# A change to a kernel

A Trainium2 kernel in raw Bass. Each change is traced through the code before it is run; then its result is given, and at the end why.

## The inputs

From the reference program:

~~~python
D_MODEL = 2048
BATCH = 1
SEQ = 256
DEPTH = 1
PLE_DIM = 256
MIX_WIDTH = D_MODEL
HG_KEY = 128
HG_VAL = 128
HG_WIDTH = MIX_WIDTH // 2
HG_HEADS = HG_WIDTH // HG_KEY
ATT_HEAD_DIM = 128
ATT_WIDTH = MIX_WIDTH - HG_WIDTH
ATT_HEADS = ATT_WIDTH // ATT_HEAD_DIM
DILATED_BRANCHES = ((128, 1), (512, 4), (2048, 16))
ATT_BLOCK = 128
CHUNK = 64
D_FF = 5632
CONV_WIDTH = 3
EPS = 1e-6
IN_SIZES = (HG_WIDTH, HG_WIDTH, HG_WIDTH, HG_WIDTH, ATT_WIDTH, ATT_WIDTH, ATT_WIDTH)
IN_COLS = sum(IN_SIZES)
MEM_LEN = 256
HEAD_DIM = 128
N_CONV_GROUPS = 4
CONV_W = N_CONV_GROUPS * HEAD_DIM
CONV_K = 31
N_FOX_HEADS = 8
FOX_W = N_FOX_HEADS * HEAD_DIM
N_MEM_HEADS = 4
MEM_W = N_MEM_HEADS * HEAD_DIM
MIX_W = CONV_W + FOX_W + MEM_W
Q_BLOCK = 128
FORGET_BIAS_INIT = 2.0
D_IN = 3 * CONV_W + 4 * FOX_W + N_FOX_HEADS + 2 * MEM_W
_drawn_inputs = setup_inputs
def setup_inputs(seed=0):
    out = dict(first_inputs(seed))
    for name, value in second_inputs(seed + 1).items():
        if name != "x":
            out[name + "_2"] = value
    return out
def setup_inputs(seed=0):
    import zlib
    import numpy as np
    out = dict(_drawn_inputs(seed))
    spreads = {}
    factors = {'conv_b': 3.489,
     'mem_2': 3.391,
     'norm_g_2': 4.972,
     'mem_norm_g_2': 8.0,
     'b_f_2': 64.0,
     'conv_b_2': 39.043,
     'conv_ln_g_2': 42.152,
     'conv_ln_b_2': 171.871,
     'w_mem_kv_2': 3.228}
    for name, (base, spread) in spreads.items():
        noise = np.random.default_rng([zlib.crc32(name.encode()), seed]).standard_normal(out[name].shape)
        drawn = base * np.exp(spread * noise) if base else spread * noise
        out[name] = __import__('jax').numpy.asarray(drawn.astype(out[name].dtype))
    for name, factor in factors.items():
        out[name] = (out[name] * factor).astype(out[name].dtype)
    return out
~~~

## The kernel

This version passes the check below. Parts that the changes do not touch are left out, as marked.

~~~python
from contextlib import ExitStack
import numpy as np
import concourse.bass as bass
from concourse import mybir
F32 = mybir.dt.float32
F32R = mybir.dt.float32r
BF16 = mybir.dt.bfloat16
U8 = mybir.dt.uint8
ALU = mybir.AluOpType
ACT = mybir.ActivationFunctionType
AX_X = mybir.AxisListType.X
P = 128
T = 256
D = 2048
KT = D // P
HEADS = 8
# ... lines 17 to 22 left out
BW = KT * P
NS = 4
EPS = 1e-6
SCALE = float(P) ** -0.5
LEVELS = 8
PARTS = 3
FOX_ROWS = 2 * PARTS * HEADS
QUARTERS = 4
# ... lines 31 to 38 stand in the diff
G_PG, U_PG = 234, 184
G_CONV, U_CONV = 250, 200
G_FOX, U_FOX = 258, 208
G_MEM, U_MEM = 290, 240
G_CG, U_CG = 298, 248
G_PW = 302
G_OUT2, U_OUT2 = 303, 252
N_BLOCKS = 319
# ... lines 47 to 57 left out
class Chain:
# ... lines 59 to 67 left out
    def leave(self, n):
        assert self.j == self.per, f"{self.sem}: {self.j} steps in the loop's body, {self.per} stated"
        self.base, self.j = self.start + n * self.per, 0
def build(nc, a, out):
    with ExitStack() as ctx:
# ... lines 73 to 75 left out
        def sb(name, shape, dt=F32):
            size = int(np.prod(shape[1:])) * mybir.dt.size(dt)
# ... lines 78 to 95 left out
        mkv = sb("mkv", [P, HEADS, T])
# ... lines 97 to 112 left out
        act_a = sb("act_a", [P, KT, 2 * T], F32R)
        big_at = at[0]
        big = sb("big", [P, FT, 2 * T], F32R)
        KB = 1024
# ... lines 117 to 120 left out
        xs_mix = big[:, 0:KT, :]
        xs_mem = big[:, KT:2 * KT, :]
# ... lines 123 to 141 left out
        iT = work1("iT", [P, T])
        vtok = work1("vtok", [P, 2, P])
        aqT = work1("aqT", [P, T])
        akT = work1("akT", [P, T])
        avT = work1("avT", [P, T])
        avtok = work1("avtok", [P, 2, P])
        hfx = work0("hfx", [P, T])
        hqx = work0("hqx", [P, T])
        hgx = work0("hgx", [P, T])
# ... lines 151 to 159 left out
        mixed = over("mixed", big_at, 64 * KB, [P, KT, T])
# ... lines 161 to 213 left out
        ps = ctx.enter_context(nc.psum_tensor("ps", [P, 2, 2 * T], F32))
# ... lines 215 to 249 left out
        def step(name, n):
            kind, before = steps[name]
            return s(kind), n + before
        w_landed = [sem(f"w_landed{i}") for i in range(NS)]
        w_hi, w_lo, w_used = sem("w_hi"), sem("w_lo"), sem("w_used")
        part_made, small_ready, out_free = sem("part_made"), sem("small_ready"), sem("out_free")
# ... lines 256 to 259 left out
        def output_made(eng, g, o, last, before):
            eng.wait_ge(*((w_used, g + 1) if o == last else (part_made, before + o + 1)))
# ... lines 262 to 276 left out
        def _(sp):
            def load(g, source, slot):
                if not (isinstance(g, int) and g < NS):
                    sp.wait_ge(w_used, g - (NS - 1))
# ... lines 281 to 289 left out
            def constant(dst, name, done="consts_in"):
                full = tuple(slice(None) for _ in dst.shape)
                sp.dma_start(dst[full], a[name]).then_inc(s(done), 16)
            for c in range(QUARTERS):
                part = cells_of(c)
                for g in range(2):
                    sp.dma_start(stage[:, g, part], a["w_a"][g][:, part])\
                        .then_inc(s(f"w_in{c}") if c < QUARTERS - 1 else w_landed[g], 16)
# ... lines 298 to 321 left out
            sp.wait_ge(w_used, G_DOWN)
# ... lines 323 to 335 left out
        def _(act):
            chain = Chain(act, scalar_step)
            link = chain.link
            def hi(start, i, per, j, cells=KT):
                slot = (start + j) % NS
                act.wait_ge(w_landed[slot], i * (16 * per // NS) + 16 * ((start + j) // NS + 1))
                act.activation(whi[:, slot, 0:cells * P], stage[:, slot, 0:cells * P], ACT.Copy).then_inc(w_hi, 1)
            def evac(u, b, ahead=0):
                act.wait_ge(w_used, u + ahead + 1)
                act.wait_ge(out_free, u + 1)
                act.activation(small[:, b, :], ps[:, b, T:2 * T], ACT.Copy).then_inc(small_ready, 1)
# ... lines 347 to 356 left out
            def split_hi(dst, src, done, scale=1.0):
                act.activation(dst, src, ACT.Copy, scale=scale).then_inc(step(done, 0)[0] if done in steps else s(done), 1)
            for c in range(QUARTERS):
                act.dma_start(x_in[:, x_part(c)], a["xT"][:, x_part(c)]).then_inc(s(f"x_in{c}"), 16)
            act.wait_ge(out_free, 2)
            act.activation(dummy[:, 1:2], dummy[:, 0:1], ACT.Copy).then_inc(small_ready, 2)
            ln_ahead()
            for c in range(QUARTERS):
                act.wait_ge(s(f"x_in{c}"), 16)
                act.activation(squares[:, quarter(c), :], h[:, quarter(c), :], ACT.Square).then_inc(step("x_squared", 0)[0], 1)
                act.wait_ge(s("xg"), (c + 1) * KT // QUARTERS)
# ... lines 368 to 381 left out
            def attention_out(n):
                wait(act, "att_out", n + 1)
                act.activation(xs_mix[:, bass.ds(HEADS + n, 1), 0:T], ps_b.unsqueeze(1), ACT.Copy).then_inc(s("att_hi"), 1)
            def recurrence_out(n):
                wait(act, "o_done", n + 1)
                act.activation(xs_mix[:, bass.ds(n, 1), 0:T], osb[:, :].unsqueeze(1), ACT.Copy).then_inc(s("o_hi"), 1)
# ... lines 388 to 390 left out
            def turned(dst, ready, done, i):
                wait(act, ready, i + 1)
                act.activation(dst[:, :, :], ps_t[:, 0:T].rearrange("p (a b) -> p a b", a=2), ACT.Copy).then_inc(s(done), 1)
# ... lines 394 to 403 left out
            def first_head():
                tanh(ef, hfx, "hf_lin", "hf_tanh", 0, scale=0.5)
                tanh(eq, hqx, "hq_lin", "hq_tanh", 0)
                evac(U_MIX + 3, 1)
                hi(G_MIX, 0, 8, 6)
                evac(U_MIX + 4, 0)
                hi(G_MIX, 0, 8, 7)
                evac(U_MIX + 5, 1)
                hi(G_MIX, 0, 8, 8)
                turned(vtok, "i_turned", "vtok_ready", 0)
                evac(U_MIX + 6, 0)
                hi(G_MIX, 0, 8, 9)
                attention_exp(0)
                tanh(eg, hgx, "hg_lin", "hg_tanh", 0)
                turned(avtok, "av_turned", "avtok_ready", 0)
            def second_head():
                start, u = G_MIX - 1, U_MIX + 7
                evac(u, 1)
                hi(start, 1, 8, 3)
                tanh(ef, hfx, "hf_lin", "hf_tanh", 1, scale=0.5)
# ... lines 424 to 426 left out
                tanh(eq, hqx, "hq_lin", "hq_tanh", 1)
# ... lines 428 to 441 left out
                recurrence_out(0)
                evac(u + 5, 0)
                hi(start, 1, 8, 8)
                attention_exp(1)
                cross(1)
                evac(u + 6, 1)
                hi(start, 1, 8, 9)
                tanh(eg, hgx, "hg_lin", "hg_tanh", 1)
# ... lines 450 to 480 stand in the diff
                if memory:
# ... lines 482 to 510 stand in the diff
                act.wait_ge(*step("h1_made", c + 1))
                for k in range(KT)[quarter(c)]:
# ... lines 513 to 532 stand in the diff
                act.wait_ge(s("up_ready"), block + 1)
                act.activation(cy[:, b, :], upb[:, b, 2:T + 2], ACT.Identity, scale=w[0], bias=w[1])\
                   .then_inc(s("tap_made"), 1)
            def split_gated(pair):
                act.wait_ge(s("gv_done"), pair + 1)
                act.activation(big[:, bass.ds(pair, 1), 0:T], cy[:, 1:2, :], ACT.Copy).then_inc(s("xs_g_hi"), 1)
            def mlp_pairs(i, first=False, last=False):
                for q in range(2):
                    u = U_UP + 4 * i + 2 * q
                    pair = 2 * i + q
                    if first and not q:
                        hi(G_UP, 0, 4, 3)
                        for n, bank in enumerate(wide_banks):
                            act.wait_ge(w_used, u + n + 1)
                            act.wait_ge(out_free, u + n + 1)
# ... lines 548 to 570 left out
            with act.Fori(0, FT // 2 - 2) as n:
# ... lines 572 to 575 left out
            def down_pair(i, last=False):
                for j in range(8):
                    if j % 4 == 3:
                        act.wait_ge(w_used, G_DOWN + 8 * i + j + 1)
                        act.wait_ge(out_free, U_DOWN + 2 * i + j // 4 + 1)
                        act.activation(small[:, j // 4, :], ps[:, j // 4, T:2 * T], ACT.Copy).then_inc(small_ready, 1)
                    if last and j == 7:
                        ln_ahead()
                        act.wait_ge(out_free, U_DOWN + KT + 2)
# ... lines 585 to 587 left out
            with act.Fori(0, KT // 2 - 1) as i:
# ... lines 589 to 617 left out
            def gate_blocks(i, first=False):
                for j in range(4):
# ... lines 620 to 622 left out
                    act.wait_ge(out_free, U_PG + k + 3)
# ... lines 624 to 651 left out
            def fox_out(n):
                wait(act, "fo_done", n + 1)
                act.activation(xs_y[:, bass.ds(GROUPS + n, 1), 0:T], fo[:, :].unsqueeze(1), ACT.Copy).then_inc(s("fo_hi"), 1)
# ... lines 655 to 755 left out
            act.wait_ge(w_used, N_BLOCKS)
# ... lines 757 to 759 left out
        def _(dve):
            chain = Chain(dve, vector_step)
            link = chain.link
            def lo(start, i, per, j, cells=KT):
                dve.wait_ge(w_hi, i * per + (start + j + 1))
                slot = (start + j) % NS
                part = slice(0, cells * P)
                dve.tensor_tensor(wlo[:, slot, part], stage[:, slot, part], whi[:, slot, part].bitcast(F32),
                                  ALU.subtract).then_inc(w_lo, 1)
            def add(u, b, dst=None):
                dve.wait_ge(small_ready, u + 1)
                dve.tensor_tensor(tmp[:, b, :] if dst is None else dst, ps[:, b, 0:T], small[:, b, :],
                                  ALU.add).then_inc(out_free, 1)
            def scaled(u, b, dst, done, by=None, factor=None):
                dve.wait_ge(out_free, u + 3)
                by = rstd[:, :] if by is None else by
                if factor is None:
                    dve.tensor_tensor(dst, tmp[:, b, :], by, ALU.mult).then_inc(s(done), 1)
                else:
                    dve.scalar_tensor_tensor(out=dst, in0=tmp[:, b, :], scalar=factor, in1=by,
                                             op0=ALU.mult, op1=ALU.mult).then_inc(s(done), 1)
# ... lines 781 to 784 left out
            dve.memset(dummy[:, :], 0.0).then_inc(out_free, 2)
            dve.memset(warm[:, :], 0.0).then_inc(out_free, 2)
            def split_x(c):
                dve.wait_ge(s("xg"), (c + 1) * KT // QUARTERS)
# ... lines 789 to 802 left out
            middle, half, ex = cols[:, 16:24], cols[:, 24:32], cols[:, 8:16]
# ... lines 804 to 815 left out
            def mem_lo(half):
                for k in range(half * KT // 2, (half + 1) * KT // 2):
                    dve.wait_ge(*step("xs_mem_hi", k + 1))
                    dve.scalar_tensor_tensor(out=xs_mem[:, k, T:2 * T], in0=mem_raw[:, k, :],
                                             scalar=column("mem_norm_g_2", k), in1=xs_mem[:, k, 0:T].bitcast(F32),
                                             op0=ALU.mult, op1=ALU.subtract).then_inc(s("xs_mem"), 1)
# ... lines 822 to 831 left out
            def attention_split(n):
                wait(dve, "att_hi", n + 1)
                dve.tensor_tensor(xs_mix[:, bass.ds(HEADS + n, 1), T:2 * T], ps_b.unsqueeze(1),
                                  xs_mix[:, bass.ds(HEADS + n, 1), 0:T].bitcast(F32), ALU.subtract).then_inc(s("att_split"), 1)
# ... lines 836 to 838 left out
            def recurrence_split(n):
                wait(dve, "o_hi", n + 1)
                dve.tensor_tensor(xs_mix[:, bass.ds(n, 1), T:2 * T], osb[:, :].unsqueeze(1),
                                  xs_mix[:, bass.ds(n, 1), 0:T].bitcast(F32), ALU.subtract).then_inc(s("mix_done"), 1)
            diag = sT[:, :].rearrange("p (c t) -> p c t", c=3)[:, 0:3:2, :]
            def place_levels(i, levels):
                for n in levels:
# ... lines 846 to 850 left out
                    if n == 0:
                        dst, made = diag, made.rearrange("p (c t) -> p c t", c=2)
                    else:
                        m = 2 ** (n - 1)
                        dst, mask = odd(diag, m), odd(mask, m)
                        made = made[:, 0:P].rearrange("p (c b m) -> p c b m", c=2, m=m)
                    dve.copy_predicated(dst, mask, made).then_inc(s("lev_used"), 1)
# ... lines 858 to 887 left out
            def first_head():
                u = U_MIX
                dve.tensor_tensor(hfx[:, :], first_outputs[0], rstd[:, :], ALU.mult).then_inc(s("hf_lin"), 1)
                dve.scalar_tensor_tensor(out=hqx[:, :], in0=first_outputs[1], scalar=0.5, in1=rstd[:, :],
                                         op0=ALU.mult, op1=ALU.mult).then_inc(s("hq_lin"), 1)
                scaled(u + 2, 0, iT[:, :], "i_ready")
                decay_made(0)
                dve.wait_ge(s("hq_lin"), 1)
                query_made(0)
                add(u + 3, 1)
                lo(G_MIX, 0, 8, 6)
                scaled(u + 3, 1, aqT[:, :], "aq_ready", factor=SCALE)
                dve.wait_ge(s("i_ready"), 1)
                add(u + 4, 0)
                lo(G_MIX, 0, 8, 7)
                scaled(u + 4, 0, akT[:, :], "ak_ready")
                dve.wait_ge(s("aq_ready"), 1)
                add(u + 5, 1)
                lo(G_MIX, 0, 8, 8)
                scaled(u + 5, 1, avT[:, :], "av_ready")
                dve.wait_ge(s("ak_ready"), 1)
                add(u + 6, 0)
                scaled(u + 6, 0, hgx[:, :], "hg_lin", factor=0.5)
                attention_max(0)
                lo(G_MIX, 0, 8, 9)
                attention_weights(0)
                gate_made(0)
            def second_head():
                start, u = G_MIX - 1, U_MIX + 7
                add(u, 1)
                scaled(u, 1, hfx[:, :], "hf_lin")
# ... lines 919 to 921 left out
                scaled(u + 1, 0, hqx[:, :], "hq_lin", factor=0.5)
# ... lines 923 to 928 left out
                scaled(u + 2, 1, iT[:, :], "i_ready")
# ... lines 930 to 933 left out
                scaled(u + 3, 0, aqT[:, :], "aq_ready", factor=SCALE)
# ... lines 935 to 938 left out
                scaled(u + 4, 1, akT[:, :], "ak_ready")
# ... lines 940 to 942 left out
                scaled(u + 5, 0, avT[:, :], "av_ready")
                recurrence_split(0)
                place_levels(1, range(4))
                attention_max(1)
                place_levels(1, range(4, LEVELS))
                add(u + 6, 1)
                scaled(u + 6, 1, hgx[:, :], "hg_lin", factor=0.5)
                lo(start, 1, 8, 9)
# ... lines 951 to 1015 stand in the diff
            by_norm = rstd[:, :].unsqueeze(1).to_broadcast([P, KT // QUARTERS, T])
            def scaled_by_norm(t, c):
                link(dve.tensor_tensor(t[:, quarter(c), :], t[:, quarter(c), :], by_norm, ALU.mult))
            def residual(t, c, name):
                dve.tensor_tensor(h[:, quarter(c), :], h[:, quarter(c), :], t[:, quarter(c), :], ALU.add).then_inc(step(name, 0)[0], 1)
            def h1_made(c):
                scaled_by_norm(mixed, c)
                residual(mixed, c, "h1_made")
            def split_h1(c):
                for k in range(KT)[quarter(c)]:
                    dve.wait_ge(*step("xs_u_hi", k + 1))
                    dve.scalar_tensor_tensor(out=act_a[:, k, T:2 * T], in0=h[:, k, :], scalar=column("ln_ffn_pre", k),
# ... lines 1028 to 1047 stand in the diff
                dve.wait_ge(s("tap_made"), block + 1)
                link(dve.scalar_tensor_tensor(out=cy[:, b, :], in0=upb[:, b, 1:T + 1], scalar=w[1], in1=cy[:, b, :],
                                              op0=ALU.mult, op1=ALU.add))
                dve.scalar_tensor_tensor(out=cy[:, b, :], in0=upb[:, b, 0:T], scalar=w[0], in1=cy[:, b, :],
                                         op0=ALU.mult, op1=ALU.add).then_inc(s(done), 1)
            def gate(pair):
                conv(2 * pair + 1, 1, "val_conv")
                dve.wait_ge(s("gelu_done"), pair + 1)
                dve.wait_ge(s("val_conv"), pair + 1)
                dve.tensor_tensor(cy[:, 1, :], cy[:, 1, :], gl[:, :], ALU.mult).then_inc(s("gv_done"), 1)
            def split_gated(pair):
                dve.wait_ge(s("xs_g_hi"), pair + 1)
                dve.tensor_tensor(big[:, bass.ds(pair, 1), T:2 * T], cy[:, 1:2, :],
                                  big[:, bass.ds(pair, 1), 0:T].bitcast(F32), ALU.subtract).then_inc(s("xs_g"), 1)
            def mlp_pairs(i, first=False, last=False):
                for q in range(2):
                    u = U_UP + 4 * i + 2 * q
                    pair = 2 * i + q
                    if first and not q:
                        for n, bank in enumerate(wide_banks):
                            dve.wait_ge(small_ready, u + n + 1)
                            dve.tensor_tensor(first_up[:, n, :], bank[:, 0:T], small[:, n, :], ALU.add).then_inc(out_free, 1)
# ... lines 1070 to 1089 left out
            with dve.Fori(0, FT // 2 - 2) as n:
                chain.enter(n, 4)
                mlp_pairs(n + 1)
                chain.leave(FT // 2 - 2)
# ... lines 1094 to 1096 left out
            def down_pair(i, last=False):
                for j in range(8):
                    if j % 4 == 3:
                        add(U_DOWN + 2 * i + j // 4, j // 4, dst=y[:, bass.ds(2 * i + j // 4, 1), :].squeeze(1))
                    if not (last and j >= 6):
                        lo(G_DOWN, i, 8, j + 3, KT if last and j + 3 >= 8 else DOWN_CELLS)
            with dve.Fori(0, KT // 2 - 1) as i:
# ... lines 1104 to 1205 left out
            def fox_split(n):
                wait(dve, "fo_hi", n + 1)
                dve.tensor_tensor(xs_y[:, bass.ds(GROUPS + n, 1), T:2 * T], fo[:, :].unsqueeze(1),
                                  xs_y[:, bass.ds(GROUPS + n, 1), 0:T].bitcast(F32), ALU.subtract).then_inc(s("fo_split"), 1)
# ... lines 1210 to 1320 left out
            def out2(i, j, ahead):
# ... lines 1322 to 1325 left out
                dve.wait_ge(out_free, u + 3)
# ... lines 1327 to 1343 left out
        def _(pool):
            chain = Chain(pool, pool_step)
            link = chain.link
            def halve(t, n, dst, done):
# ... lines 1348 to 1350 left out
                pool.tensor_tensor(dst, t[:, 0, :], t[:, 1, :], ALU.add).then_inc(event(done)[0], 1)
            pool.wait_ge(s("xs_x"), QUARTERS)
# ... lines 1353 to 1395 left out
            squares_and_gain(KT, lambda i: mixed[:, bass.ds(i, 1), :], sq1[:, :].unsqueeze(1),
                             lambda i: pool.wait_ge(out_free, U_OUT + i + 3), "mixed", "ln_mix_post")
# ... lines 1398 to 1403 left out
            def token_norm(i, first=False):
                for q in range(4):
                    n = 4 * i + q
                    pool.wait_ge(out_free, U_UP + n + 3)
# ... lines 1408 to 1427 left out
            for k in range(HEADS):
                pool.tensor_tensor(mkv[:, k, :], mkv[:, k, :], acc[:, :], ALU.mult).then_inc(s("mkv_ready"), 1)
            pool.wait_ge(s("mkv_ready"), HEADS)
            squares_and_gain(KT - 1, lambda i: y[:, bass.ds(i, 1), :], sq2[:, :].unsqueeze(1),
                             lambda i: pool.wait_ge(out_free, U_DOWN + i + 3), "y", "ln_ffn_post")
# ... lines 1433 to 1438 left out
            def add_tap(i, j):
                made = (sg_c, usq)[j % 2]
                for half in range(2):
                    pair = slice(2 * half, 2 * half + 2)
                    pool.wait_ge(s("product_made"), i * 16 + 4 * j + 2 * half + 2)
                    if not (isinstance(i, int) and j == 1):
                        pool.wait_ge(s("product_added"), i * 8 + 2 * (j - 1) + half - 1)
# ... lines 1446 to 1461 left out
        def _(pe):
            def product(slot, c, act, bank, start, stop):
                dst = ps[:, bank, :] if isinstance(bank, int) else bank
# ... lines 1465 to 1467 left out
            def cells(slot, bank, xs, order, opens=True, closes=True, ready=None):
                for n, c in enumerate(order):
                    if ready is not None:
                        ready(c)
                    ins = product(slot, c, xs[:, c, :], bank, opens and n == 0, closes and n == len(order) - 1)
                return ins
            def await_block(start, i, per, j, u):
                pe.wait_ge(w_lo, i * per + (start + j + 1))
                pe.wait_ge(out_free, u + 1)
            def whole(start, i, per, j, u, bank, xs, order=tuple(range(KT)), ready=None):
                await_block(start, i, per, j, u)
                cells((start + j) % NS, bank, xs, order, ready=ready).then_inc(w_used, 1)
            def column_sums(dst, srcs, waits, done):
# ... lines 1481 to 1528 left out
            def value_turned(i):
                wait(pe, "i_ready", i + 1)
# ... lines 1531 to 1537 left out
            def attention_scores(i):
                wait(pe, "aq_ready", i + 1)
                wait(pe, "ak_ready", i + 1)
                wait(pe, "att_max", i)
                masked_scores(aqT, akT, lambda rows, n: ()).then_inc(s("sc_ready"), 1)
            def attention_value_turned(i):
                wait(pe, "av_ready", i + 1)
                wait(pe, "vtok_ready", i + 1)
                turn(ps_t[:, 0:P], avT[:, 0:P], None, 0)
                turn(ps_t[:, P:T], avT[:, P:T], "av_turned")
# ... lines 1548 to 1551 left out
            def last_block(start, i, u, b):
                await_block(start, i, 8, 6, u + 6)
                cells((start + 6) % NS, b, act_a, range(3 * KT // 4), closes=False)
                levels(i, range(4, LEVELS + 1))
                cells((start + 6) % NS, b, act_a, range(3 * KT // 4, KT), opens=False).then_inc(w_used, 1)
            def first_head():
                u = U_MIX
                pe.wait_ge(out_free, 4)
                for n in range(WARM):
                    pe.matmul(ps_sc[:, :], warm[:, 0:P], warm[:, :], start=True, stop=True)
                for c in range(QUARTERS):
                    for g, dst in enumerate(first_outputs):
                        pe.wait_ge(*first_landed(g, c))
                        for k in range(KT)[quarter(c)]:
                            if g == 0:
                                pe.wait_ge(s("xg"), k + 1)
                            ins = pe.matmul(dst, stage[:, g, k * P:(k + 1) * P], xg[:, k, :], start=k == 0, stop=k == KT - 1)
                        if c == QUARTERS - 1:
                            ins.then_inc(w_used, 1)
                pe.wait_ge(w_lo, 3)
                cells(2, 0, act_a, range(KT),
                      ready=lambda c: pe.wait_ge(s("xs_x"), c * QUARTERS // KT + 1)).then_inc(w_used, 1)
                await_block(G_MIX, 0, 8, 3, u + 3)
                cells(3, 1, act_a, range(KT // 2), closes=False)
                pe.wait_ge(s("consts_in"), 7 * 16)
                column_sums(ps_a, [acc[:, :]], lambda n: event("x_sum"), "x_summed")
                cells(3, 1, act_a, range(KT // 2, KT), opens=False).then_inc(w_used, 1)
                whole(G_MIX, 0, 8, 4, u + 4, 0, act_a)
                whole(G_MIX, 0, 8, 5, u + 5, 1, act_a)
                value_turned(0)
                whole(G_MIX, 0, 8, 6, u + 6, 0, act_a)
                attention_scores(0)
                attention_value_turned(0)
            def second_head():
                start, u = G_MIX - 1, U_MIX + 7
                whole(start, 1, 8, 0, u, 1, act_a)
                attention_turned(0)
                early_levels(0)
                whole(start, 1, 8, 1, u + 1, 0, act_a)
                attention_out(0)
                levels(0, range(4, LEVELS + 1))
                whole(start, 1, 8, 2, u + 2, 1, act_a)
                recurrence_weighted(0)
                whole(start, 1, 8, 3, u + 3, 0, act_a)
                recurrence_summed(0)
                whole(start, 1, 8, 4, u + 4, 1, act_a)
                value_turned(1)
                whole(start, 1, 8, 5, u + 5, 0, act_a)
                attention_scores(1)
                early_levels(1)
# ... lines 1602 to 1663 stand in the diff
                        pe.wait_ge(w_lo, G_UP + j + 1)
                    ins = cells((G_UP + j) % NS, bank, act_a, range(KT)[quarter(c)], opens=c == 0, closes=c == QUARTERS - 1,
                                ready=None if j else lambda c: pe.wait_ge(s("xs_u"), c + 1))
# ... lines 1667 to 1676 stand in the diff
            with pe.Fori(0, FT // 2 - 1) as i:
                for j in range(4):
                    whole(G_UP + 4, i, 4, j, U_UP + 4 + 4 * i + j, j % 2, act_a)
            column_sums(ps_sc[:, 0:T], [acc[:, :]], lambda n: event("mem_sum"), "mem_summed")
            with pe.Fori(0, KT // 2) as i:
                for j in range(8):
                    part, bank = j % 4, j // 4
                    pe.wait_ge(w_lo, G_DOWN + 8 * i + j + 1)
                    if part == 0:
                        pe.wait_ge(out_free, U_DOWN + 2 * i + bank + 1)
# ... lines 1687 to 1691 left out
                    ins.then_inc(w_used, 1)
# ... lines 1693 to 1695 left out
            def parts(g, outs, last, per, xs, pairs_from=None):
                pe.wait_ge(w_lo, g + 1)
                for o in outs:
                    if pairs_from is None:
                        place = whole_outputs[o]
                    else:
# ... lines 1702 to 1704 left out
                        if pair >= len(pair_banks) - 2:
                            pe.wait_ge(out_free, U_PG + 2)
# ... lines 1707 to 1713 left out
                    ins.then_inc(w_used if o == last else part_made, 1)
# ... lines 1715 to 1719 left out
            for c in range(QUARTERS):
                for j in range(2):
# ... lines 1722 to 1724 left out
                    ins = cells((G_PG + j) % NS, j, xs_h, range(KT)[quarter(c)], opens=c == 0, closes=c == QUARTERS - 1,
                                ready=None if j else lambda c: pe.wait_ge(s("xs_h"), c * QUARTERS // KT + 1))
                    if c == QUARTERS - 1:
                        ins.then_inc(w_used, 1)
            for j in range(2, 4):
                whole(G_PG, 0, 0, j, U_PG + j, j % 2, xs_h)
            with pe.Fori(0, 3) as i:
                for j in range(4):
                    whole(G_PG + 4, i, 4, j, U_PG + 4 + 4 * i + j, j % 2, xs_h)
            late = KT - 2
            for j in range(2):
                await_block(G_CONV, 0, 0, j, U_CONV + j)
                cells((G_CONV + j) % NS, j, act_a, range(late), closes=False,
                      ready=None if j else lambda c: pe.wait_ge(s("xs_n"), c + 1))
            for j in range(2):
                cells((G_CONV + j) % NS, j, act_a, range(late, KT), opens=False,
                      ready=None if j else lambda c: pe.wait_ge(s("xs_n"), c + 1)).then_inc(w_used, 1)
# ... lines 1742 to 1791 left out
            for n in range(MEM_HEADS):
                u = U_MEM + 2 * n
                whole(G_MEM, 0, 0, 2 * n, u, 0, act_a)
                if n:
                    memory_turned(n - 1)
                    whole(G_MEM, 0, 0, 2 * n + 1, u + 1, 1, act_a)
                else:
                    await_block(G_MEM, 0, 0, 1, u + 1)
                    cells((G_MEM + 1) % NS, 1, act_a, range(KT // 2), closes=False)
                    fox_turned(HEADS - 1)
                    cells((G_MEM + 1) % NS, 1, act_a, range(KT // 2, KT), opens=False).then_inc(w_used, 1)
                memory_out(n - 1) if n else fox_out(HEADS - 1)
                pe.wait_ge(s("mq_ready"), n + 1)
                for t in range(2):
                    ins = pe.matmul(ps_sc[:, t * T:t * T + T], fqT[:, t * P:t * P + P], mkv[:, n, :], start=True, stop=True)
                ins.then_inc(s("msc_ready"), 1)
                turn(ps_b[:, 0:P], mkv[:, MEM_HEADS + n, 0:P], None, 0)
                turn(ps_b[:, P:T], mkv[:, MEM_HEADS + n, P:T], "mv_turned")
# ... lines 1810 to 1813 left out
            for k in range(GROUPS):
                whole(G_CG, 0, 0, k, U_CG + k, k % 2, act_a)
# ... lines 1816 to 1824 left out
            with pe.Fori(0, 3) as i:
                for j in range(4):
                    whole(G_OUT2, i, 4, j, U_OUT2 + 4 * i + j, j % 2, xs_y, order,
                          ready=None if j else lambda c: c == 0 and pe.wait_ge(s("xs_yc"), GROUPS))
            for j in range(3):
                whole(G_OUT2, 3, 4, j, U_OUT2 + 12 + j, j % 2, xs_y, order)
# ... lines 1831 to 1839 left out
            ins.then_inc(w_used, 1)
            column_sums(ps_a, [acc[:, :], sq4[:, 1, :]],
                        lambda n: event("h4_last_sq") if n else step("h4_acc", KT - 1), "h4_summed")
def kernel(**inputs):
    import concourse.bacc as bacc
    from concourse.bass_utils import run_bass_kernel_spmd
    f32, b16 = np.float32, mybir.dt.np(BF16)
    get = {n: np.asarray(x) for n, x in inputs.items()}
    def features(x):
        return np.ascontiguousarray(x.T.reshape(-1, P, x.shape[0]).transpose(1, 0, 2))
    def vector(x):
        return x.reshape(-1, P).T
    def blocks(w):
        k, n = w.shape
        return w.reshape(k // P, P, n // P, P).transpose(2, 1, 0, 3).reshape(n // P, P, k)
    w_in, w_in2 = get["w_in"][0], get["w_in_2"][0]
# ... lines 1856 to 1865 stand in the diff
    fw = HEADS * P
    at = np.cumsum([0, c, c, c, fw, fw, fw, HEADS, fw, c, c])
    cv_a, cv_b, cv_g, fq, fk, fv, fl, fg, mq, mg = (w_in2[:, a:b] for a, b in zip(at[:-1], at[1:]))
    conv = np.stack([blocks(cv_a), blocks(cv_b)], axis=1).reshape(2 * GROUPS, P, BW)
    fox = np.stack([blocks(fq), blocks(fk), blocks(fv), blocks(fg)], axis=1).reshape(4 * HEADS, P, BW)
    mem = np.stack([blocks(mq), blocks(mg)], axis=1).reshape(2 * MEM_HEADS, P, BW)
    pw = blocks(get["w_conv_pw_2"][0]).transpose(1, 0, 2).reshape(1, P, BW)
    w_b = np.concatenate([w_pe, blocks(get["w_pg"][0]), conv, fox, mem, blocks(cv_g), pw, blocks(get["w_out_2"][0])])
    wfg = np.ascontiguousarray(np.tile(fl.reshape(KT, P, HEADS).transpose(1, 0, 2), 2 * PARTS))
    bfox = np.tile(get["b_f_2"].reshape(HEADS), 2 * PARTS).reshape(FOX_ROWS, 1)
    fox_rows = np.zeros((2, PARTS, HEADS, 2 * HEADS + 2 + PARTS), f32)
    fox_rows[0, :, :, :HEADS], fox_rows[1, :, :, 2 * HEADS] = np.eye(HEADS), 1
    fox_rows[1, :, :, HEADS:2 * HEADS], fox_rows[0, :, :, 2 * HEADS + 1] = -np.eye(HEADS), 1
# ... lines 1879 to 1881 left out
    cw = np.stack([vector(x) for x in (*get["conv_w"][0], get["conv_b"][0])], axis=2)
    cw = np.stack([cw[:, :FT], cw[:, FT:]], axis=2).reshape(P, 8 * FT)
    taps = np.stack([vector(x) for x in get["conv_w_2"][0]], axis=2).reshape(P, GROUPS * TAPS)
    vec = np.concatenate([
        vector(get["lb_logits"]), vector(get["hgrn_norm"]), vector(get["ln_mix_post"]),
        vector(get["ln_ffn_pre"]), cw, vector(get["ln_ffn_post"]), vector(get["norm_g_2"]), vector(get["mem_norm_g_2"]),
        taps, vector(get["conv_b_2"]), vector(get["conv_ln_g_2"]), vector(get["conv_ln_b_2"]), vector(get["final_g_2"])],
        axis=1)
    t, k = np.arange(T)[:, None], np.arange(T)[None, :]
    def tiles(m):
        return np.ascontiguousarray(np.concatenate([m[:P, :P], m[P:, :]], axis=1))
    dist = t - k
    count = sum(((dist >= 0) & (dist <= w) & (dist % d == 0)).astype(f32) for w, d in ((128, 1), (512, 4), (2048, 16)))
    one = np.arange(P)
# ... lines 1896 to 1899 left out
    lmask = np.stack([np.concatenate([m, m], axis=1) for m in lmask], axis=1).astype(b16)
    arrays = {
        "xT": np.concatenate([vector(get["ln_mix_pre"]), features(get["x"][0]).reshape(P, KT * T)], axis=1),
        "memT": features(get["mem_2"][0]), "pT": features(get["p"][0, 0]),
        "w_a": w_a, "w_down": w_down, "w_b": w_b, "wfg": wfg, "bfox": bfox, "fox_rows": fox_rows, "vec": vec,
        "ident": np.eye(P, dtype=f32), "ones": np.ones((P, P), f32), "mult": tiles(count).astype(b16),
        "bias_att": tiles(np.where(count > 0, 0.0, MASKED)).astype(b16),
        "bias_fox": tiles(np.where(dist >= 0, 0.0, MASKED)).astype(b16), "lmask": lmask,
# ... lines 1908 to 1910 left out
    for name, x in arrays.items():
        sent[f"in_{name}"] = np.ascontiguousarray(x)
# ... lines 1913 to 1917 left out
    return np.ascontiguousarray(got.transpose(1, 0, 2).reshape(D, T).T).reshape(1, T, D)
~~~

## The check

Each version is built for the chip and then run in the instruction-level simulator with its race detector on. The run must end, and the outputs must be finite and agree with the reference within bounds. A version can fail by a data race, a semaphore race, a deadlock, NaN or inf, wrong values, a read of memory that it has not written, or a refusal by the build. The simulator fills memory that was never written with NaN and refuses most reads of bytes that still belong to an earlier tile.

## Change 1, to the kernel above

~~~diff
--- before.py
+++ after.py
@@ -31,8 +31,8 @@
 WARM = 22
 MASKED = -1e30
 G_MIX, U_MIX = 0, 0
-G_OUT, U_OUT = 61, 61
-G_FILL, U_FILL = 77, 77
+G_OUT, U_OUT = 60, 60
+G_FILL, U_FILL = 76, 76
 G_UP, U_UP = 80, 80
 G_DOWN, U_DOWN = 168, 168
 G_PE = 232
@@ -450,31 +450,31 @@
                 turned(avtok, "av_turned", "avtok_ready", 1)
                 recurrence_squared(1)
                 mem_hi(1)
-            def mixers_head(i, before, memory=True):
-                start, u = G_MIX - 2, U_MIX + i * 8 - 2
-                evac(u, 0)
+            def mixers_head(i, before, memory=True, behind=0):
+                start, u = G_MIX - 2 - behind, U_MIX + i * 8 - 2 - behind
+                evac(u, behind)
                 hi(start, i, 8, 3)
                 tanh(ef, hfx, "hf_lin", "hf_tanh", i, scale=0.5)
                 attention_turned(before)
-                evac(u + 1, 1)
+                evac(u + 1, 1 - behind)
                 hi(start, i, 8, 4)
                 tanh(eq, hqx, "hq_lin", "hq_tanh", i)
                 attention_out(before)
-                evac(u + 2, 0)
+                evac(u + 2, behind)
                 hi(start, i, 8, 5)
                 inverse_root(var[:, :], (s("var_ready"), before + 1), s("o_norm"))
-                evac(u + 3, 1)
+                evac(u + 3, 1 - behind)
                 hi(start, i, 8, 6)
                 recurrence_out(before)
-                evac(u + 4, 0)
+                evac(u + 4, behind)
                 hi(start, i, 8, 7)
                 turned(vtok, "i_turned", "vtok_ready", i)
-                evac(u + 5, 1)
+                evac(u + 5, 1 - behind)
                 hi(start, i, 8, 8)
                 attention_exp(i)
                 if not memory:
                     cross(i)
-                evac(u + 6, 0)
+                evac(u + 6, behind)
                 if memory:
                     hi(start, i, 8, 9)
                 tanh(eg, hgx, "hg_lin", "hg_tanh", i)
@@ -482,29 +482,30 @@
                     cross(i)
                 turned(avtok, "av_turned", "avtok_ready", i)
                 if memory:
-                    evac(u + 7, 1)
+                    evac(u + 7, 1 - behind)
                     hi(start, i, 8, 10)
                 recurrence_squared(i)
                 if not memory:
                     hi(start, i, 8, 9)
             first_head()
             second_head()
-            with act.Fori(0, HEADS - 3) as n:
+            with act.Fori(0, HEADS - 4) as n:
                 chain.enter(n, 1)
                 mixers_head(n + 2, n + 1)
-                chain.leave(HEADS - 3)
-            mixers_head(HEADS - 1, HEADS - 2, memory=False)
+                chain.leave(HEADS - 4)
+            mixers_head(HEADS - 2, HEADS - 3, memory=False)
+            mixers_head(HEADS - 1, HEADS - 2, memory=False, behind=1)
             attention_turned(HEADS - 1)
             inverse_root(var[:, :], (s("var_ready"), HEADS), s("o_norm"))
             attention_out(HEADS - 1)
             recurrence_out(HEADS - 1)
             ln_ahead()
             for j in range(4):
-                evac(U_OUT + j, (j + 1) % 2)
+                evac(U_OUT + j, j % 2)
                 hi(G_OUT, 0, 0, j + 3)
             with act.Fori(0, 3) as i:
                 for j in range(4):
-                    evac(U_OUT + 4 + 4 * i + j, (j + 1) % 2)
+                    evac(U_OUT + 4 + 4 * i + j, j % 2)
                     hi(G_OUT + 4, i, 4, j + 3)
             norm(rstd[:, :], "mixed", ps_a)
             def split_h1(c):
@@ -513,20 +514,11 @@
                     split_hi(act_a[:, k, 0:T], h[:, k, :], "xs_u_hi", column("ln_ffn_pre", k))
             def square_h1(c):
                 act.activation(mixed[:, quarter(c), :], h[:, quarter(c), :], ACT.Square).then_inc(step("h1_sq", 0)[0], 1)
-            evac(U_FILL, 1)
-            hi(G_FILL, 0, 0, 3)
-            split_h1(0)
-            square_h1(0)
-            evac(U_FILL + 1, 0)
-            hi(G_FILL, 0, 0, 4)
-            split_h1(1)
-            square_h1(1)
-            evac(U_FILL + 2, 1)
-            hi(G_FILL, 0, 0, 5)
-            split_h1(2)
-            split_h1(3)
-            square_h1(2)
-            square_h1(3)
+            for c in range(QUARTERS):
+                evac(U_FILL + c, c % 2)
+                hi(G_FILL, 0, 0, c + 3)
+                split_h1(c)
+                square_h1(c)
             ln_ahead()
             def first_tap(block, b):
                 w = [vec[:, bass.ds(V["conv"] + 4 * block + c, 1)] for c in (2, 3)]
@@ -951,65 +943,66 @@
                 attention_weights(1)
                 gate_made(1)
                 mem_lo(1)
-            def mixers_head(i, before, memory=True):
-                start, u = G_MIX - 2, U_MIX + i * 8 - 2
-                add(u, 0)
-                scaled(u, 0, hfx[:, :], "hf_lin")
+            def mixers_head(i, before, memory=True, behind=0):
+                start, u = G_MIX - 2 - behind, U_MIX + i * 8 - 2 - behind
+                add(u, behind)
+                scaled(u, behind, hfx[:, :], "hf_lin")
                 lo(start, i, 8, 3)
                 recurrence_gated(before)
                 decay_made(i)
-                add(u + 1, 1)
-                scaled(u + 1, 1, hqx[:, :], "hq_lin", factor=0.5)
+                add(u + 1, 1 - behind)
+                scaled(u + 1, 1 - behind, hqx[:, :], "hq_lin", factor=0.5)
                 lo(start, i, 8, 4)
                 query_made(i)
                 attention_split(before)
-                add(u + 2, 0)
+                add(u + 2, behind)
                 lo(start, i, 8, 5)
-                scaled(u + 2, 0, iT[:, :], "i_ready")
-                add(u + 3, 1)
+                scaled(u + 2, behind, iT[:, :], "i_ready")
+                add(u + 3, 1 - behind)
                 lo(start, i, 8, 6)
-                scaled(u + 3, 1, aqT[:, :], "aq_ready", factor=SCALE)
+                scaled(u + 3, 1 - behind, aqT[:, :], "aq_ready", factor=SCALE)
                 recurrence_normed(before)
-                add(u + 4, 0)
+                add(u + 4, behind)
                 lo(start, i, 8, 7)
-                scaled(u + 4, 0, akT[:, :], "ak_ready")
+                scaled(u + 4, behind, akT[:, :], "ak_ready")
                 recurrence_split(before)
                 place_levels(i, range(4))
-                add(u + 5, 1)
+                add(u + 5, 1 - behind)
                 lo(start, i, 8, 8)
-                scaled(u + 5, 1, avT[:, :], "av_ready")
+                scaled(u + 5, 1 - behind, avT[:, :], "av_ready")
                 attention_max(i)
                 if not memory:
                     place_levels(i, range(4, LEVELS))
-                add(u + 6, 0)
+                add(u + 6, behind)
                 if memory:
                     lo(start, i, 8, 9)
-                scaled(u + 6, 0, hgx[:, :], "hg_lin", factor=0.5)
+                scaled(u + 6, behind, hgx[:, :], "hg_lin", factor=0.5)
                 if memory:
                     place_levels(i, range(4, LEVELS))
                 attention_weights(i)
                 if memory:
-                    add(u + 7, 1, dst=mkv[:, bass.ds(i, 1), :].squeeze(1))
+                    add(u + 7, 1 - behind, dst=mkv[:, bass.ds(i, 1), :].squeeze(1))
                     lo(start, i, 8, 10)
                 gate_made(i)
             first_head()
             second_head()
-            with dve.Fori(0, HEADS - 3) as n:
+            with dve.Fori(0, HEADS - 4) as n:
                 chain.enter(n, 10)
                 mixers_head(n + 2, n + 1)
-                chain.leave(HEADS - 3)
-            mixers_head(HEADS - 1, HEADS - 2, memory=False)
+                chain.leave(HEADS - 4)
+            mixers_head(HEADS - 2, HEADS - 3, memory=False)
+            mixers_head(HEADS - 1, HEADS - 2, memory=False, behind=1)
             recurrence_gated(HEADS - 1)
-            lo(G_MIX - 2, HEADS - 1, 8, 9)
+            lo(G_MIX - 3, HEADS - 1, 8, 9)
             attention_split(HEADS - 1)
             recurrence_normed(HEADS - 1)
             recurrence_split(HEADS - 1)
             for j in range(4):
-                add(U_OUT + j, (j + 1) % 2, dst=mixed[:, j, :])
+                add(U_OUT + j, j % 2, dst=mixed[:, j, :])
                 lo(G_OUT, 0, 0, j + 3)
             with dve.Fori(0, 3) as i:
                 for j in range(4):
-                    add(U_OUT + 4 + 4 * i + j, (j + 1) % 2, dst=mixed[:, bass.ds(4 + 4 * i + j, 1), :].squeeze(1))
+                    add(U_OUT + 4 + 4 * i + j, j % 2, dst=mixed[:, bass.ds(4 + 4 * i + j, 1), :].squeeze(1))
                     lo(G_OUT + 4, i, 4, j + 3)
             dve.wait_ge(*step("mixed_gain", KT))
             dve.wait_ge(*event("mixed_norm"))
@@ -1028,20 +1021,11 @@
                                              in1=act_a[:, k, 0:T].bitcast(F32), op0=ALU.mult, op1=ALU.subtract)\
                        .then_inc(s("xs_u"), 1)
             dve.wait_ge(s("x_back"), QUARTERS * 16)
-            h1_made(0)
-            split_h1(0)
-            add(U_FILL, 1, dst=mkv[:, 0, :])
-            lo(G_FILL, 0, 0, 3)
-            h1_made(1)
-            split_h1(1)
-            add(U_FILL + 1, 0, dst=mkv[:, 1, :])
-            lo(G_FILL, 0, 0, 4)
-            h1_made(2)
-            h1_made(3)
-            split_h1(2)
-            split_h1(3)
-            add(U_FILL + 2, 1, dst=mkv[:, HEADS - 1, :])
-            lo(G_FILL, 0, 0, 5)
+            for c, kept in enumerate((0, 1, HEADS - 2, HEADS - 1)):
+                h1_made(c)
+                split_h1(c)
+                add(U_FILL + c, c % 2, dst=mkv[:, kept, :])
+                lo(G_FILL, 0, 0, c + 3)
             link(dve.memset(upb[:, :, 0:2], 0.0))
             def conv(block, b, done):
                 w = [vec[:, bass.ds(V["conv"] + 4 * block + c, 1)] for c in range(2)]
@@ -1602,62 +1586,63 @@
                 last_block(start, 1, u, 1)
                 attention_value_turned(1)
                 recurrence_weighted(1)
-            def mixers_head(i, before, memory=True):
-                start, u = G_MIX - 2, U_MIX + i * 8 - 2
-                whole(start, i, 8, 0, u, 0, act_a)
+            def mixers_head(i, before, memory=True, behind=0):
+                start, u = G_MIX - 2 - behind, U_MIX + i * 8 - 2 - behind
+                whole(start, i, 8, 0, u, behind, act_a)
                 recurrence_summed(before)
                 attention_turned(before)
-                whole(start, i, 8, 1, u + 1, 1, act_a)
+                whole(start, i, 8, 1, u + 1, 1 - behind, act_a)
                 attention_out(before)
-                whole(start, i, 8, 2, u + 2, 0, act_a)
-                whole(start, i, 8, 3, u + 3, 1, act_a)
-                whole(start, i, 8, 4, u + 4, 0, act_a)
+                whole(start, i, 8, 2, u + 2, behind, act_a)
+                whole(start, i, 8, 3, u + 3, 1 - behind, act_a)
+                whole(start, i, 8, 4, u + 4, behind, act_a)
                 value_turned(i)
                 early_levels(i)
-                whole(start, i, 8, 5, u + 5, 1, act_a)
+                whole(start, i, 8, 5, u + 5, 1 - behind, act_a)
                 attention_scores(i)
                 if memory:
-                    whole(start, i, 8, 6, u + 6, 0, act_a)
+                    whole(start, i, 8, 6, u + 6, behind, act_a)
                     levels(i, range(4, LEVELS + 1))
                 else:
-                    last_block(start, i, u, 0)
+                    last_block(start, i, u, behind)
                 attention_value_turned(i)
                 if memory:
                     pe.wait_ge(s("xs_mem"), KT)
-                    whole(start, i, 8, 7, u + 7, 1, xs_mem)
+                    whole(start, i, 8, 7, u + 7, 1 - behind, xs_mem)
                 recurrence_weighted(i)
             first_head()
             second_head()
-            with pe.Fori(0, HEADS - 3) as n:
+            with pe.Fori(0, HEADS - 4) as n:
                 mixers_head(n + 2, n + 1)
-            mixers_head(HEADS - 1, HEADS - 2, memory=False)
+            mixers_head(HEADS - 2, HEADS - 3, memory=False)
+            mixers_head(HEADS - 1, HEADS - 2, memory=False, behind=1)
             late = (HEADS - 1, 2 * HEADS - 1)
             known = [c for c in range(KT) if c not in late]
             half = len(known) // 2
             pe.wait_ge(s("mix_done"), HEADS - 1)
             await_block(G_OUT, 0, 0, 0, U_OUT)
-            cells(G_OUT % NS, 1, xs_mix, known, closes=False)
+            cells(G_OUT % NS, 0, xs_mix, known, closes=False)
             recurrence_summed(HEADS - 1)
             attention_turned(HEADS - 1)
             await_block(G_OUT, 0, 0, 1, U_OUT + 1)
-            cells((G_OUT + 1) % NS, 0, xs_mix, known[:half], closes=False)
+            cells((G_OUT + 1) % NS, 1, xs_mix, known[:half], closes=False)
             attention_out(HEADS - 1)
-            cells((G_OUT + 1) % NS, 0, xs_mix, known[half:], opens=False, closes=False)
+            cells((G_OUT + 1) % NS, 1, xs_mix, known[half:], opens=False, closes=False)
             pe.wait_ge(s("att_split"), HEADS)
             pe.wait_ge(s("mix_done"), HEADS)
             for j in range(2):
-                cells((G_OUT + j) % NS, (j + 1) % 2, xs_mix, late, opens=False).then_inc(w_used, 1)
+                cells((G_OUT + j) % NS, j % 2, xs_mix, late, opens=False).then_inc(w_used, 1)
             for j in range(2, 4):
-                whole(G_OUT, 0, 0, j, U_OUT + j, (j + 1) % 2, xs_mix)
+                whole(G_OUT, 0, 0, j, U_OUT + j, j % 2, xs_mix)
             with pe.Fori(0, 3) as i:
                 for j in range(4):
-                    whole(G_OUT + 4, i, 4, j, U_OUT + 4 + 4 * i + j, (j + 1) % 2, xs_mix)
+                    whole(G_OUT + 4, i, 4, j, U_OUT + 4 + 4 * i + j, j % 2, xs_mix)
             await_block(G_FILL, 0, 0, 0, U_FILL)
-            cells(G_FILL % NS, 1, xs_mem, range(KT // 2), closes=False)
+            cells(G_FILL % NS, 0, xs_mem, range(KT // 2), closes=False)
             column_sums(ps_a, [acc[:, :]], lambda n: step("mixed_acc", KT), "mixed_summed")
-            cells(G_FILL % NS, 1, xs_mem, range(KT // 2, KT), opens=False).then_inc(w_used, 1)
-            whole(G_FILL, 0, 0, 1, U_FILL + 1, 0, xs_mem)
-            whole(G_FILL, 0, 0, 2, U_FILL + 2, 1, xs_mem)
+            cells(G_FILL % NS, 0, xs_mem, range(KT // 2, KT), opens=False).then_inc(w_used, 1)
+            for j in range(1, 4):
+                whole(G_FILL, 0, 0, j, U_FILL + j, j % 2, xs_mem)
             for c in range(QUARTERS):
                 for j, bank in enumerate(wide_banks):
                     if c == 0:
@@ -1667,10 +1652,10 @@
                     if c == QUARTERS - 1:
                         ins.then_inc(w_used, 1)
             pe.wait_ge(w_lo, G_UP + 3)
-            pe.wait_ge(out_free, U_FILL + 4)
+            pe.wait_ge(out_free, U_UP + 1)
             cells((G_UP + 2) % NS, 0, act_a, range(KT)).then_inc(w_used, 1)
             pe.wait_ge(w_lo, G_UP + 4)
-            pe.wait_ge(out_free, U_FILL + 5)
+            pe.wait_ge(out_free, U_UP + 2)
             cells((G_UP + 3) % NS, 1, act_a, range(3 * KT // 4), closes=False)
             column_sums(ps_b, [acc[:, :]], lambda n: event("h1_sum"), "h1_summed")
             cells((G_UP + 3) % NS, 1, act_a, range(3 * KT // 4, KT), opens=False).then_inc(w_used, 1)
@@ -1856,10 +1841,10 @@
     hq, hf, hi, hg, aq, ak, av = (blocks(w) for w in np.split(w_in, 7, axis=1))
     mkv = blocks(get["w_mem_kv_2"][0])
     mix = np.stack([hf, hq, hi, aq, ak, av, hg, mkv], axis=1).reshape(8 * HEADS, P, BW)
-    mix = np.delete(mix, [7, 15, 8 * HEADS - 1], axis=0)
+    mix = np.delete(mix, [7, 15, 8 * HEADS - 9, 8 * HEADS - 1], axis=0)
     up = blocks(get["w_up"][0])
     up = np.stack([up[:FT], up[FT:]], axis=1).reshape(2 * FT, P, BW)
-    w_a = np.concatenate([mix, blocks(get["w_out"][0]), mkv[[0, 1, HEADS - 1]], up])
+    w_a = np.concatenate([mix, blocks(get["w_out"][0]), mkv[[0, 1, HEADS - 2, HEADS - 1]], up])
     w_down = get["w_down"][0].reshape(4, DOWN_CELLS, P, KT, P).transpose(3, 0, 2, 1, 4).reshape(4 * KT, P, DOWN_CELLS * P)
     w_pe = blocks(get["w_pe"][0]).reshape(2, 8, P, 2, P).transpose(0, 2, 1, 3, 4).reshape(2, P, BW)
     c = GROUPS * P
~~~

### Trace

1. Hunks in order.
   - Constants: `G_OUT` and `U_OUT` go 61→60, `G_FILL` and `U_FILL` 77→76; `G_UP` stays 80.
   - ScalarE `mixers_head` gains `behind`, which shifts `start`, `u` and the PSUM bank. The loop drops to `HEADS - 4` trips, and head 6 is peeled with `memory=False`. Out and fill parities flip, and fill becomes a four-trip loop.
   - VectorE gets the same, plus `lo(G_MIX - 3, HEADS - 1, 8, 9)` and a fourth `mkv` row, `HEADS - 2`.
   - TensorE gets the same banks, four fill blocks, and the `U_UP + 1` and `U_UP + 2` waits.
   - Host: `np.delete` drops row 55 too, and `w_a` gains `mkv[HEADS - 2]`.

2. Does the block numbering close? Heads 0 and 1 hold 7 blocks each (0..6, 7..13). Heads 2..5 hold 8 each, head 2 at 14..21 and head 5 at 38..45. Head 6 has start -2+48 = 46 and 7 blocks, 46..52. Head 7 has start -3+56 = 53, giving 53..59. Out is 60..75, fill 76..79, up from 80. The deleted rows 7, 15, 55 and 63 leave 60 blocks in `mix`, so `w_a` has the right order. Closed by `np.delete(mix, [7, 15, 8 * HEADS - 9, 8 * HEADS - 1], axis=0)`.

3. Do banks agree across the engines? Head 6 starts at u = 46 on bank 0 and ends at 52 on bank 0. Head 7 starts at 53 on bank `behind` = 1 and ends at 59 on bank 1. Out 60 is on bank 0, fill 76 on bank 0 and fill 79 on bank 1. TensorE `whole`, ScalarE `evac` and VectorE `add` take the same expressions, so bank is u mod 2 throughout. TensorE's `pe.wait_ge(out_free, u + 1)` covers the add of u-2, the last reader of that bank. `U_UP + 1` = 81 and `U_UP + 2` = 82 equal the old 77+4 and 77+5. No bank conflict here.

4. ScalarE's high parts, counted through `w_hi`. Head 5 converts j = 3..10, blocks 41..48. Head 6 with `memory=False` converts j = 3..8 in the body and j = 9 in the tail `if not memory: hi(start, i, 8, 9)`, so blocks 49..55. Head 7 converts 53+3 = 56 up to 62. Out begins with `hi(G_OUT, 0, 0, 3)` = 63. The sequence is gapless. The landing wait for block 56 is 7·32 + 16·(0//4+1) = 240, the fifteenth load of slot 0, which is right; block 62 gives 224+32 = 256, also right.

5. VectorE's low parts, counted through `w_lo`. Head 5 issues j = 3..10, blocks 41..48. Head 6 issues `lo(start, i, 8, 3)` to `lo(start, i, 8, 8)`, blocks 49..54. Its j = 9 stands under `if memory:`, and j = 10 likewise, so neither runs. After that only `gate_made(i)` follows. Head 7 then starts at `lo(start, i, 8, 3)` with start -3, which is block 56. Where is block 55's low part made?

6. In the earlier version a `memory=False` head occurred once, and its j = 9 came from the explicit line after the tail, `lo(G_MIX - 2, HEADS - 1, 8, 9)`. The changed line `lo(G_MIX - 3, HEADS - 1, 8, 9)` serves head 7 only: -3+56+9 = 62. No printed line between the two peeled calls does it for head 6, and helpers such as `gate_made(i)` and `recurrence_gated(before)` receive no block start. So block 55 gets a `hi` and no `lo`: one increment of `w_lo` is missing.

7. What follows at once? After head 6, `w_lo` is 55 (blocks 0..54, as `pe.wait_ge(w_lo, 3)` for block 2 sets the scale). TensorE blocks 53 and 54 need 54 and 55, both met. Block 55, head 7's j = 2, waits for 7·8-3+2+1 = 56. VectorE does `add(u, behind)` for 53, then block 56's low part under `dve.wait_ge(w_hi, 57)`. ScalarE reaches 57 after `evac(53)` and `hi` 56. That raises `w_lo` to 56, so TensorE proceeds and multiplies block 55 with `wlo` slot 3, which still holds block 51's low part. Those bytes were written and ordered, so nothing is read unwritten; the products are slightly off.

8. Is this a race? From here TensorE's wait for g+1 is met by the low part of block g+1 rather than g. VectorE emits them in order and block g's is earlier, so the wait is only stricter. The `hi` of block 55 is covered too, since the low part of 56 waited for 57 on `w_hi`. A reload of a slot is held by `sp.wait_ge(w_used, g - (NS - 1))`, so block 59 cannot overwrite slot 3 before block 55 is used. All `w_lo` increments come from VectorE. No unordered pair appears.

9. Does the deficit stall the steady part? The low part of g+1 is issued after `add` of g-2, which needs only TensorE's block g-2. With the lookahead of three, the chain keeps moving: block 56 needs `w_lo` 57, supplied by block 57's low part after `add(54)`. Out, fill and up all use j+3, so they move as well.

10. Does anything restore the count? Each wait is absolute: `pe.wait_ge(w_lo, G_DOWN + 8 * i + j + 1)`, `pe.wait_ge(w_lo, g + 1)` in `parts`, and `await_block`. After the last down pair, `lo` stops at j = 5, block 168+56+8 = 232, leaving `w_lo` at 232 while `parts(232, ...)` asks for 233. Whether the next low part is issued before that product's result is needed depends on left-out lines. Block 318, the last, needs 319 on the same scale while only 318 increments exist; its own wait is left out. `act.wait_ge(w_used, N_BLOCKS)` needs that block finished.

11. Remaining places, briefly. `mkv` rows 2..5 come from the loop and 0, 1, 6, 7 from fill via `enumerate((0, 1, HEADS - 2, HEADS - 1))`, matching `w_a`. Fill's `evac`, `hi`, `add` and `lo` all run c = 0..3 with lookahead to block 82. The ScalarE order of `split_h1(c)` after `evac(U_FILL + c)` meets a VectorE order of `h1_made(c)`, `split_h1(c)`, `add`. `split_h1(c)` on VectorE needs ScalarE's, which needs `h1_made(c)` and `evac`, and the latter needs TensorE and the earlier add. No cycle there.

12. Weighing. The missing low part of block 55 is certain on every schedule. It makes one block's correction stale, but the values would only be compared if the run ended. The shortfall of one in `w_lo` leaves TensorE waiting for a count VectorE never reaches, at block 318 at the latest and possibly near block 232. ScalarE then waits on `w_used`. The forecast is a hang, with wrong values as the lesser alternative.

Verdict before the run: it deadlocks (chance of passing: 3 in 100).

### Result

The version read memory that it had not written, or went out of bounds.

~~~text
RuntimeError: Attempt to read data for sbuf tensor wlo_50 (id: 7) accessed memory that's potentially conflicting with
  - stage_49 (line 78, 
~~~

## Trying a fix

Steps 5 and 6 found the missing `lo` of block 55. The cut message names `wlo_50` as read and `stage_49` as conflicting; `wlo` likely overlays `stage`, so slot 3 holds block 55's raw load. The repair supplies that `lo` between VectorE's peeled heads.

~~~diff
--- before.py
+++ after.py
@@ -992,4 +992,5 @@
                 chain.leave(HEADS - 4)
             mixers_head(HEADS - 2, HEADS - 3, memory=False)
+            lo(G_MIX - 2, HEADS - 2, 8, 9)
             mixers_head(HEADS - 1, HEADS - 2, memory=False, behind=1)
             recurrence_gated(HEADS - 1)
~~~

The new line waits for 48 - 2 + 10 = 56 on `w_hi`, makes block 55's low part, and brings `w_lo` to 56 before head 7. Its wait needs ScalarE's `recurrence_squared` of head 6, which the loop's next `add` also needs through `evac`, so no new cycle is expected. The later counts close again at 319. The remaining risk is a left-out line that still assumes three fill blocks or one head without memory work; that seems the smaller chance. Chance of passing: 83 in 100.

The patched version passed the check.

The run confirms that block 55's low part was what the check missed, and that its new place closes no cycle; the patched version was not run on a chip. This is a cure: it gives up no part of the change and adds no wait beyond the step's own. That `wlo` overlays `stage`, and that the counts close at 319, rest partly on left-out lines. No run tested the fill hunks alone. The "next `add`" that the try names is head 7's first, in the second peeled call; the loop has ended by then.

## Why change 1 failed

The deciding rule is the checker's: it refuses most reads of bytes still held under another tile's name. Before the change one head alone ran with `memory=False`, and the `lo` written out after it made its last low part.

On a chip (not run), with that overlay, block 55's raw weights would enter as the low part, giving grossly wrong products.

The trace in hindsight. Step 7 went wrong after steps 5 and 6: it said slot 3 "still holds block 51's low part" and "nothing is read unwritten". That assumed `wlo` has bytes of its own; with the overlay the bytes had been written, but by a load into `stage` and not as `wlo`. No step added up the space. Per partition, `big` takes 88 KiB, `act_a` 32, `mkv` 8, and 4-byte `stage` and `whi` 32 each: 192 KiB, against about 208 usable in the Trainium skill, before `h` and the rest. A 4-byte `wlo` of its own would bring this to 224. The declarations of `stage`, `whi` and `wlo` are left out, so their sizes are inferred from their use. `lo` reads `stage` and `whi` together, so those two cannot share bytes; `wlo`, written from `stage` cell by cell, can. With that overlay, the load of block 55, admitted at `w_used` 52, had replaced block 51's bytes, and the error would not be "slightly off".

Step 12 repeated the mistake in "makes one block's correction stale", and ranked a hang at block 318 or near 232 above a fault met at block 55. The shortfall of one in `w_lo` is real on the printed counts, but the failing run stopped before it could matter, so no run showed that hang. The patched version does not have the shortfall.

To carry over. When a loop trip is peeled with a flag that moves a step outside the body, check that every engine keeps its step for each block. If one is missing, ask whose bytes the consumer then reads, adding up buffer sizes to see whether the operand can have memory of its own.
